# A change to a kernel

A Trainium2 kernel in raw Bass. Each change is traced through the code before it is run; then its result is given, and at the end why.

## The inputs

From the reference program:

~~~python
D_MODEL = 1024
BATCH = 1
SEQ = 512
DEPTH = 1
DEC_BATCH = 8
DEC_SEQ = 1
PAST_LEN = 4096
PAGE_SIZE = 128
D_A = D_MODEL
D_B = D_MODEL
N_MEM = 256
N_XHEADS = 4
D_XHEAD = D_MODEL // N_XHEADS
D_X = N_XHEADS * D_XHEAD
N_BRANCH = 3
K_A = 3
K_B = 31
D_FF = -(-8 * D_MODEL // (3 * 256)) * 256
SPLIT_SIZES = (D_A, D_A, D_A, D_B, D_B, D_X, N_BRANCH * D_MODEL)
D_IN = sum(SPLIT_SIZES)
EPS = 1e-6
kernel_name = "gated_branch_conv_xattn_decoder_step"
_drawn_inputs = setup_inputs
def setup_inputs(seed: int = 0) -> dict:
    key = jax.random.key(seed)
    ks = jax.random.split(key, 32)
    f32 = jnp.float32
    def nrm(k, shape, scale):
        return jax.random.normal(k, shape, f32) * scale
    def gain(k, shape):
        return 1.0 + 0.05 * jax.random.normal(k, shape, f32)
    L = DEPTH
    return {
        "x_prompt": nrm(ks[0], (BATCH, SEQ, D_MODEL), 1.0),
        "x_sample": nrm(ks[1], (DEC_BATCH, DEC_SEQ, D_MODEL), 1.0),
        "mem_prompt": nrm(ks[2], (BATCH, N_MEM, D_MODEL), 1.0),
        "cache_mem_k": nrm(ks[3], (L, DEC_BATCH, N_MEM, N_XHEADS, D_XHEAD), 1.0),
        "cache_mem_v": nrm(ks[4], (L, DEC_BATCH, N_MEM, N_XHEADS, D_XHEAD), 1.0),
        "state_conv_a": nrm(ks[5], (L, DEC_BATCH, K_A - 1, D_A), 1.0),
        "state_conv_b": nrm(ks[6], (L, DEC_BATCH, K_B - 1, D_B), 1.0),
        "norm_mix": gain(ks[7], (L, D_MODEL)),
        "w_in": nrm(ks[8], (L, D_MODEL, D_IN), D_MODEL ** -0.5),
        "b_gate": nrm(ks[9], (L, N_BRANCH * D_MODEL), 0.1),
        "conv_a_w": nrm(ks[10], (L, K_A, D_A), K_A ** -0.5),
        "w_out_a": nrm(ks[11], (L, D_A, D_MODEL), D_A ** -0.5),
        "conv_b_w": nrm(ks[12], (L, K_B, D_B), K_B ** -0.5),
        "conv_b_bias": nrm(ks[13], (L, D_B), 0.1),
        "ln_b_g": gain(ks[14], (L, D_B)),
        "ln_b_b": nrm(ks[15], (L, D_B), 0.1),
        "w_out_b": nrm(ks[16], (L, D_B, D_MODEL), D_B ** -0.5),
        "norm_mem": gain(ks[17], (L, D_MODEL)),
        "w_k": nrm(ks[18], (L, D_MODEL, N_XHEADS, D_XHEAD), D_MODEL ** -0.5),
        "w_v": nrm(ks[19], (L, D_MODEL, N_XHEADS, D_XHEAD), D_MODEL ** -0.5),
        "w_out_x": nrm(ks[20], (L, D_X, D_MODEL), D_X ** -0.5),
        "w_o": nrm(ks[21], (L, D_MODEL, D_MODEL), D_MODEL ** -0.5),
        "norm_ffn": gain(ks[22], (L, D_MODEL)),
        "w_ff_gate": nrm(ks[23], (L, D_MODEL, D_FF), D_MODEL ** -0.5),
        "w_ff_up": nrm(ks[24], (L, D_MODEL, D_FF), D_MODEL ** -0.5),
        "w_ff_down": nrm(ks[25], (L, D_FF, D_MODEL), D_FF ** -0.5),
        "norm_final": gain(ks[26], (D_MODEL,)),
    }
def setup_inputs(seed=0):
    import zlib
    import numpy as np
    out = dict(_drawn_inputs(seed))
    spreads = {}
    factors = {'ln_b_g': 3.178}
    for name, (base, spread) in spreads.items():
        noise = np.random.default_rng([zlib.crc32(name.encode()), seed]).standard_normal(out[name].shape)
        drawn = base * np.exp(spread * noise) if base else spread * noise
        out[name] = __import__('jax').numpy.asarray(drawn.astype(out[name].dtype))
    for name, factor in factors.items():
        out[name] = (out[name] * factor).astype(out[name].dtype)
    return out
~~~

## The kernel

This version passes the check below. Parts that the changes do not touch are left out, as marked.

~~~python
import itertools
from contextlib import ExitStack
import numpy as np
import concourse.bass as bass
from concourse import mybir
P = 128
D = 1024
KT = D // P
TP, TS = 512, 8
TOK = TP + TS
HALF = TOK // 2
N_MEM, NH, DH = 256, 4, 256
# ... lines 13 to 15 left out
CW = 256
HK = KT // 2
# ... lines 18 to 20 left out
SLOT = PAD + TOK
SG = 2 + TOK
MA = 16
WARM = 16
COL_AB, COL_AC, COL_AX, COL_BV, COL_BG, COL_Q, COL_GATE = (n * D for n in range(7))
BR_A, BR_B, BR_X = range(3)
(R_CB, R_MIX, R_BG, R_CA, R_CBIAS, R_LNG, R_LNB, R_FFN, R_MEM, R_ALL) = (
    0, 31, 32, 35, 38, 39, 40, 41, 42, 43)
# ... lines 29 to 35 stand in the diff
        nonlocal n
        T[name] = n
        n += count
    use("gm")
    use("mem", 2)
    for c in range(8):
        use(f"kv{c}")
        if 1 <= c <= NH:
# ... lines 44 to 50 left out
    for h in range(NH):
# ... lines 52 to 61 left out
    use("c0")
    use("pt3")
    use("c1")
# ... lines 65 to 70 stand in the diff
    use("x", 16)
    use("ba", 8)
    use("ctail")
# ... lines 74 to 86 left out
def decoder_step(nc, x_prompt, x_sample, mem_prompt, cache_mem_k, cache_mem_v, state_conv_a,
# ... lines 88 to 92 left out
    ALU, ACT, AX = mybir.AluOpType, mybir.ActivationFunctionType, mybir.AxisListType
    T = number_uses()
    def chunks(w):
        return w.rearrange("(k p) n -> p k n", p=P)
    win = chunks(w_in[0])
# ... lines 98 to 101 left out
    kcache, vcache = (c[0].rearrange("s m h e -> (s m) (h e)").rearrange("(p a) c -> p a c", a=MA)
                      for c in (cache_mem_k, cache_mem_v))
    kout, vout = (o[0, 0].rearrange("m h e -> m (h e)").rearrange("(t p) c -> p t c", p=P)
                  for o in (mem_k_out, mem_v_out))
# ... lines 106 to 113 stand in the diff
    def align(off):
        return -(-off // 32) * 32
    def at(name, shape, dt, off):
        size = 4 * int(np.prod(shape[1:]))
        used[name] = off + size
        return nc.alloc_sbuf_tensor_at(name, shape, dt, offset=base + off)
    CH_B = KT * CW * 4
    o_raw, o_wh, o_wl = 0, 2 * CH_B, 4 * CH_B
    o_bh = 6 * CH_B
    ACTV = KT * TOK
# ... lines 124 to 126 left out
    o_mg = align(o_ub + 4 * (KT + 1) * SLOT)
    o_h = o_mg + 4 * ACTV
    o_sm = o_h + 4 * ACTV
    w_raw = at("w_raw", [P, 2, KT, CW], f32, o_raw)
    w_h = at("w_h", [P, 2, KT, CW], f32r, o_wh)
    w_l = at("w_l", [P, 2, KT, CW], f32r, o_wl)
# ... lines 133 to 136 left out
    xn = [part(b, 0) for b in (big_h, big_l)]
    br = [part(b, 1) for b in (big_h, big_l)]
# ... lines 139 to 141 left out
    vM = [part(b, 2, 2 * D, D, KT * N_MEM) for b in (big_h, big_l)]
    mid = [b[:, 0:FT * TOK].rearrange("p (k t) -> p k t", t=TOK) for b in (big_h, big_l)]
    mid_f = [b[:, 0:FT * TOK] for b in (big_h, big_l)]
    o_p2h, o_p2l = o_bh + 8 * ACTV, o_bl + 8 * ACTV
    x_st = at("x_st", [P, 4, D], f32, o_bh)
    xT = at("xT", [P, KT, TOK], f32, o_bl)
    nrm_2 = at("nrm_2", [P, KT, P], f32, o_p2h)
# ... lines 149 to 154 left out
    merged = at("merged", [P, KT, TOK], f32, o_mg)
# ... lines 156 to 160 left out
    par = at("par", [P, 3, P], f32, o_h)
    kv_f = at("kv_f", [P, 2, 2, CW], f32, o_h + 4 * D)
    gm_row = at("gm_row", [KT, P], f32, o_h + 8 * D)
# ... lines 164 to 170 stand in the diff
    hg = [at(f"hg_{n}", [P, KT, TOK], f32r, o_ub + 4 * ACTV * i) for i, n in enumerate("hl")]
    y_st = at("y_st", [P, 4, D], f32, o_ub)
    ys_st = at("ys_st", [TS, D], f32, o_ub + 16 * D)
# ... lines 174 to 176 left out
    sg = at("sg", [P, 2, SG], f32, o)
    p_f = at("p_f", [P, 4, N_MEM], f32, o)
    nrm_t = at("nrm_t", [P, KT, P], f32, o)
# ... lines 180 to 186 stand in the diff
    prm = at("prm", [P, R_ALL, KT], f32, o)
    o += 4 * KT * R_ALL
    ysb = at("ysb", [P, KT, TS], f32, o)
# ... lines 190 to 194 left out
    sc = at("sc", [P, NH, MA], f32, o)
    o += 256
    pT = at("pT", [P, NH, MA], f32, o)
    o += 256
    sel = at("sel", [P, TS], f32, o)
    o += 32
    ones = at("ones", [P, 8], f32, o)
    eps = ones[:, 4:5]
    o += 32
# ... lines 204 to 210 stand in the diff
    def flat(t):
        return t[:, :, :].rearrange("p a b -> p (a b)")
    prm_f, ubyb_f, merged_f, yA_f = flat(prm), flat(ubyb), flat(merged), flat(yA)
    def param(tile, row):
        if isinstance(tile, int):
# ... lines 216 to 218 left out
    with ctx:
        acc = [ctx.enter_context(nc.psum_tensor(f"acc{n}", [P, 2, 512], f32)) for n in range(4)]
        def sem(name):
            return ctx.enter_context(nc.semaphore(name))
        acc_done = sem("acc_done")
        acc_read = sem("acc_read")
        w_loaded = [sem("w_loaded0"), sem("w_loaded1")]
        w_hi = sem("w_hi")
        hi_used = sem("hi_used")
        w_neg = sem("w_neg")
        w_sub = sem("w_sub")
        w_rest = [sem("w_rest0"), sem("w_rest1")]
# ... lines 231 to 256 left out
        at_max = sem("at_max")
        at_step = sem("at_step")
        k_loaded = [sem("k_loaded0"), sem("k_loaded1")]
# ... lines 260 to 273 stand in the diff
        u_used = sem("u_used")
        ca_step = sem("ca_step")
        v_hi = sem("v_hi")
# ... lines 277 to 312 left out
        stored = sem("stored")
        block = ctx.enter_context(nc.Block())
        def halves(use):
# ... lines 316 to 324 stand in the diff
        def two(ap):
            return ap.rearrange("p (h t) -> p h t", h=2)
        def f(ap):
            return ap.bitcast(f32)
# ... lines 329 to 338 stand in the diff
            def rows(n, src):
                count = src.shape[0]
                sp.dma_start(stage[n][0:count, :], src).then_inc(row_in[n], 16)
# ... lines 342 to 344 left out
            sp.dma_start(w_raw[:, 0, 0:HK, :], wk[:, 0:HK, 0:CW]).then_inc(w_first, 16)
            rows(1, mem_prompt[0, P:2 * P, :])
            sp.dma_start(w_raw[:, 0, HK:KT, :], wk[:, HK:KT, 0:CW]).then_inc(w_loaded[0], 16)
            sp.wait_ge(row_in[1], 16)
            load(1, 1, wk, CW)
            sp.wait_ge(w_loaded[0], 16)
            x_rows(0)
            x_rows(1)
            load(2, 0, wk, 2 * CW)
# ... lines 354 to 356 left out
            for c in range(3, 8):
                load(c, c % 2, wk if c < 4 else wv, (c % 4) * CW)
                if c < 5:
# ... lines 360 to 375 stand in the diff
                load(C_BA + j, j % 2, win, COL_AB + j * CW)
            for j in range(8):
                load(C_A + j, j % 2, *((woa, j // 2 * CW) if j % 2 else (win, COL_GATE + BR_A * D + j // 2 * CW)))
            for j in range(4):
                load(C_GB + j, j % 2, win, COL_GATE + BR_B * D + j * CW)
            for j in range(4):
                load(C_OB + j, j % 2, wob, j * CW)
            for j in range(4):
                load(C_WO + j, j % 2, wo, j * CW)
            sp.dma_start(conv_b_sample[0, :, 0:PAD - 1, :], state_conv_b[0, :, 1:PAD, :]).then_inc(stored, 16)
            sp.dma_start(conv_a_sample[0, :, 0:1, :], state_conv_a[0, :, 1:2, :]).then_inc(stored, 16)
            with sp.Fori(0, FT // 2) as i:
                load((i, 2, C_F), 0, wfg, i * CW)
                load((i, 2, C_F + 1), 1, wfu, i * CW)
            for p in range(4):
                for g, (k0, kn) in enumerate(((0, 8), (8, 8), (16, 6))):
                    load(C_D + 3 * p + g, (3 * p + g) % 2, wfd, p * CW, k0, kn)
            sp.wait_ge(stored, 16 * 2)
            for s in range(2):
                sp.wait_ge(kv_stored[s], 16 * 4)
            sp.wait_ge(ubo_stored, 32)
            sp.wait_ge(uao_stored, 32)
            sp.wait_ge(y_out, 16 * 5)
        @block.gpsimd
        def _(pool):
# ... lines 401 to 403 left out
            nc.gpsimd.memset(st[:, :], 1.0).then_inc(stats_clear, 1)
# ... lines 405 to 407 left out
            nc.gpsimd.memset(sel[:, :], 1.0).then_inc(sel_made, 1)
            pool.wait_ge(sel_made, 1)
            nc.gpsimd.affine_select(out=sel[:, :], in_=sel[:, :], compare_op=ALU.is_ge, fill=0.0, base=0,
                                    pattern=[[-MA, TS]], channel_multiplier=1).then_inc(sel_made, 1)
# ... lines 412 to 430 stand in the diff
                act.wait_ge(acc_done, use + 1)
            def hi_part(slot):
                for s in range(2):
                    ks = slice(s * HK, (s + 1) * HK)
                    nc.scalar.activation(w_h[:, slot, ks, :], w_raw[:, slot, ks, :], ACT.Copy).then_inc(w_hi, 1)
            def negative(slot):
                nc.scalar.activation(w_l[:, slot, :, :], w_raw[:, slot, :, :], ACT.Copy, scale=-1.0).then_inc(w_neg, 1)
            def split(c, slot, last_use=None):
                act.wait_ge(w_loaded[slot], (c // 2 + 1) * 16)
# ... lines 440 to 446 stand in the diff
                act.wait_ge(w_loaded[j % 2], i * (8 * per_body) + 16 * ((c0 + j) // 2 + 1))
                act.wait_ge(hi_used, i * per_body + (c0 + j - 1))
# ... lines 449 to 454 left out
            def parameters(w, row, count, first=0):
                src = w.rearrange("r (t p) -> (r t) p", p=P)
                a = row * KT + first
                act.dma_start(par[a % P:a % P + count, a // P, :], src[first:first + count, :]).then_inc(prow_in, 16)
# ... lines 459 to 464 left out
            def squares(n, rows):
                act.wait_ge(row_in[n], 16)
                act.wait_ge(sumsq, n)
                nc.scalar.activation(junk_norm[0:rows, :], stage[n][0:rows, :], ACT.Square,
                                     accum_out=ss[0:rows, n:n + 1]).then_inc(sumsq, 1)
            def norm_tile(use, dst, cols, rows, src=nrm_t):
                act.wait_ge(acc_read, use + 1)
                nc.scalar.activation(dst[:, :, cols], src[:, :, 0:rows], ACT.Copy).then_inc(nrm_hi, 1)
            act.wait_ge(w_first, 16)
            nc.scalar.activation(w_h[:, 0, 0:HK, :], w_raw[:, 0, 0:HK, :], ACT.Copy).then_inc(w_hi, 1)
            norm_tile(T["mem"], mn[0], slice(0, P), P)
            act.wait_ge(w_loaded[0], 16)
            nc.scalar.activation(w_h[:, 0, HK:KT, :], w_raw[:, 0, HK:KT, :], ACT.Copy).then_inc(w_hi, 1)
# ... lines 478 to 487 left out
            for c in range(8):
# ... lines 489 to 497 left out
                if c >= 4:
                    nc.scalar.activation(vM[0][:, :, (c - 4) * CW:(c - 3) * CW], kv_f[:, c % 2, :, :],
                                         ACT.Copy).then_inc(mv_hi, 1)
# ... lines 501 to 525 left out
            def probs_t(h):
                use = T[f"pt{h}"]
                done(use)
                nc.scalar.activation(pt_hl[0][:, :, :], acc[use % 4][:, :, :], ACT.Copy).then_inc(at_hi, 1)
# ... lines 530 to 536 left out
            def q_part(h, j):
# ... lines 538 to 541 left out
                nc.scalar.activation(two(q_hl[0][:, j, :]), halves(use), ACT.Copy).then_inc(q_hi, 1)
            for h in range(NH):
# ... lines 544 to 552 left out
                if h:
                    out_t(h - 1)
                    if h > 1:
                        act.wait_ge(k_used, 2 * h - 2)
                        load_k(h - 1, 1)
                    act.wait_ge(k_used, 2 * h - 1)
# ... lines 559 to 564 left out
                for t in range(4):
                    nc.scalar.activation(p_f[:, t, :], acc[use % 4][:, t // 2, (t % 2) * N_MEM:(t % 2 + 1) * N_MEM],
                                         ACT.Exp, bias=nb[:, t:t + 1], scale=DH ** -0.5,
                                         accum_out=rsum[:, t:t + 1]).then_inc(at_exp, 1)
            def load_v(h):
                for n in range(2):
                    act.dma_start(v_st[h % 2][:, n * TS:(n + 1) * TS, :],
                                  vcache[:, n * TS:(n + 1) * TS, h * DH:(h + 1) * DH]).then_inc(v_loaded[h % 2][n], 16)
            def c_copy(n, use):
# ... lines 574 to 584 stand in the diff
            act.wait_ge(k_used, 6)
# ... lines 586 to 617 stand in the diff
                    for p in range(2):
                        u0 = i * 8 + (t0 + 4 * p)
                        split_in_loop(i, 4, c0, 2 * p + 1, u0 - 1)
                        for j in range(2):
                            done(u0 + j)
                            act.wait_ge(acc_read, u0)
                            nc.scalar.activation(two(sg[:, j, 2:SG]), halves(t0 + 4 * p + j), ACT.Sigmoid,
                                                 bias=param(i * 4 + (2 * p + j), row)).then_inc(sig, 1)
                        split_in_loop(i, 4, c0, 2 * p + 2, u0 + 1)
            act.wait_ge(u_used, 1 + KT)
            gate_stage(T["x"], C_X, R_BG + BR_X, x_sig)
            for n in range(KT):
# ... lines 630 to 632 left out
                nc.scalar.activation(br[0][:, n, :], yA[:, n, :], ACT.Copy).then_inc(ba_hi, 1)
# ... lines 634 to 637 left out
            def gate_b(n, use):
# ... lines 639 to 643 left out
                nc.scalar.activation(two(sgB[:, n, :]), halves(use), ACT.Sigmoid,
                                     bias=param(n, R_BG + BR_B)).then_inc(gb_sig, 1)
# ... lines 646 to 656 left out
            def z_hi_part(k):
# ... lines 658 to 660 left out
                nc.scalar.activation(zb[0][:, k, :], ubyb[:, k, 0:TOK], ACT.Copy).then_inc(z_hi, 1)
# ... lines 662 to 673 left out
            nc.scalar.activation(two(sg[:, 1, 0:TOK]), halves(gb + 5), ACT.Sqrt, bias=eps).then_inc(ln_root, 1)
# ... lines 675 to 694 left out
            for n in range(KT):
# ... lines 696 to 700 left out
                nc.scalar.activation(hg[0][:, n, :], h_sb[:, n, :], ACT.Copy,
                                     scale=param(n, R_FFN)).then_inc(h_hi, 1)
# ... lines 703 to 741 left out
            for part_n, (a, b, read) in enumerate(y_cols):
                act.wait_ge(acc_read, read)
                for t in range(5):
                    src = y_st[:, t, a:b] if t < 4 else ys_st[:, a:b]
# ... lines 746 to 748 left out
                    nc.scalar.activation(junk[0:rows, 0:b - a], src, ACT.Square,
                                         accum_out=ssy[0:rows, 5 * part_n + t:5 * part_n + t + 1]).then_inc(y_sq, 1)
# ... lines 751 to 762 left out
        def _(dve):
            V = nc.vector
            def done(use):
                dve.wait_ge(acc_done, use + 1)
# ... lines 767 to 841 left out
            for c in range(8):
# ... lines 843 to 865 left out
                if c >= 4:
                    dve.wait_ge(mv_hi, c - 3)
                    cols = slice((c - 4) * CW, (c - 3) * CW)
# ... lines 869 to 942 left out
            def query_rows(h):
                use = T[f"qr{h}"]
                done(use)
                V.tensor_copy(qrep[:, h % 2, :], acc[use % 4][:, 0, 0:DH]).then_inc(acc_read, 1)
            def sample_scores(h, u):
# ... lines 948 to 952 left out
                ins.then_inc(k_used, 1)
            def score_max(h):
# ... lines 955 to 957 left out
                V.reduce_max(mx[:, :], scores, AX.X).then_inc(at_step, 1)
                dve.wait_ge(at_step, 2 * h + 1)
                V.tensor_scalar(nb[:, :], mx[:, :], -(DH ** -0.5), None, ALU.mult).then_inc(at_max, 1)
            def normalise(h, release):
                dve.wait_ge(at_exp, 4 * h + 4)
                V.reciprocal(rrec[:, :], rsum[:, :]).then_inc(at_step, 1)
                dve.wait_ge(at_step, 2 * h + 2)
                V.tensor_tensor(p_f[:, :, :], p_f[:, :, :],
                                rrec[:, :].rearrange("p (t m) -> p t m", m=1).broadcast_to([P, 4, N_MEM]),
                                ALU.mult).then_inc(acc_read, release)
# ... lines 968 to 994 left out
            probs_lo(3, 2)
            sample_scores(3, 0)
# ... lines 997 to 1015 stand in the diff
                    if a % TS == 0:
                        dve.wait_ge(v_loaded[h % 2][a // TS], 16 * (h // 2 + 1))
                    o_ = o_acc[:, h % 2, a % 2, :]
                    v, p = v_st[h % 2][:, a, :], pT[:, h, a:a + 1]
                    if a < 2:
                        ins = V.tensor_scalar(o_, v, p, None, ALU.mult)
                    else:
# ... lines 1023 to 1050 stand in the diff
                    y = yA[:, n, 0:TP]
                    V.tensor_scalar(y, sg[:, j, 0:TP], param(n, R_CA), None, ALU.mult).then_inc(ca_step, 1)
                    V.scalar_tensor_tensor(yA[:, n, TP:TOK], sg[:, j, SG - TS:SG], param(n, R_CA + 2),
                                           ysa[:, n, :], ALU.mult, ALU.add)
                    V.tensor_copy(ua_tail[:, n, :], sg[:, j, SG - TS - 2:SG])
                    for k in (1, 2):
# ... lines 1057 to 1067 stand in the diff
                    u0 = i * 8 + (T["x"] + 4 * p)
                    conv(i + 4, Q4[2 * p])
                    dve.wait_ge(x_sig, i * 4 + (2 * p + 2))
                    for j in range(2):
                        done(u0 + (2 + j))
                        dst = merged_f[:, bass.ds(i * (4 * TOK) + (2 * p + j) * TOK, TOK)]
                        V.tensor_tensor(two(dst), halves(T["x"] + 4 * p + 2 + j), two(sg[:, j, 2:SG]),
                                        ALU.mult).then_inc(acc_read, 1 if j else 3)
                        if j == 0:
                            conv(i + 4, Q4[2 * p + 1])
            def ba_lo_part(n):
                dve.wait_ge(ba_hi, n + 1)
                V.tensor_tensor(br[1][:, n, :], yA[:, n, :], f(br[0][:, n, :]), ALU.subtract).then_inc(ba_lo, 1)
            dve.wait_ge(u_used, 1 + KT)
            for n in range(KT):
                done(T["ba"] + n)
                V.tensor_tensor(two(yA[:, n, :]), halves(T["ba"] + n), two(yA[:, n, :]), ALU.mult) \
# ... lines 1085 to 1094 left out
            for k in range(1, KT - 1):
                V.tensor_tensor(ln_sum[:, :], ubyb[:, k, 0:TOK], ubyb[:, 0, 0:TOK] if k == 1 else ln_sum[:, :],
                                ALU.add).then_inc(ln_step, 1)
                dve.wait_ge(ln_step, k)
            for it in range(4):
# ... lines 1100 to 1102 left out
                else:
                    dve.wait_ge(cs_step, KT)
                    dve.wait_ge(cv_step, KT * K_B)
                    V.tensor_tensor(ln_sum[:, :], ubyb[:, KT - 1, 0:TOK], ln_sum[:, :], ALU.add).then_inc(ln_step, 1)
                dve.wait_ge(a_sig, 2 * it + 2)
# ... lines 1108 to 1196 left out
            def middle(i, u_gate, u_up, gate, up, release):
# ... lines 1198 to 1213 left out
                for j in range(2):
                    dve.wait_ge(f_hi, i * 2 + (j + 1))
                    cols = bass.ds(i * (2 * TOK) + j * TOK, TOK)
# ... lines 1217 to 1226 left out
            def rows_out(p):
                for j in range(2):
                    use = T[f"y{p}"] + j
                    cols = slice((2 * p + j) * P, (2 * p + j + 1) * P)
                    done(use)
                    V.tensor_copy(y_st[:, :, cols], acc[use % 4][:, 0, :].rearrange("p (t c) -> p t c", c=P))
                    V.tensor_copy(ys_st[:, cols], acc[use % 4][0:TS, 1, 0:P]).then_inc(acc_read, 1)
# ... lines 1234 to 1242 left out
            V.tensor_reduce(rfin[:, :], ssy.rearrange("p (c t) -> p t c", c=3), AX.X, ALU.add).then_inc(y_step, 1)
            dve.wait_ge(y_step, 1)
            V.tensor_scalar(ssy[:, 0:5], rfin[:, :], 1.0 / D, EPS, ALU.mult, ALU.add).then_inc(y_step, 1)
# ... lines 1246 to 1255 left out
        def _(pe):
            M = nc.tensor
            def free(use):
                if not isinstance(use, int) or use >= 4:
                    pe.wait_ge(acc_read, use - 3)
            def flip(out, src):
                rows = src.shape[0]
                return M.transpose(out, src, ident[0:rows, 0:rows])
            def flip8(use, src, rows):
                for k in range(KT):
                    last = flip(acc[use % 4][:, k // 4, (k % 4) * P:(k % 4) * P + rows], src[0:rows, k * P:(k + 1) * P])
                last.then_inc(acc_done, 1)
            def flip8_back(use, src, cols, count):
                for k in range(KT):
                    last = flip(acc[use % 4][0:count, k // 4, (k % 4) * P:(k % 4 + 1) * P], src(k)[:, cols])
                last.then_inc(acc_done, 1)
            def tile_hi(slot, j, use, x, k_at=0, ks=KT, start=True, first_half=None, ready=None):
                out = acc[use % 4]
                cols = slice(j * P, (j + 1) * P)
                for k in range(ks):
                    if ready is not None:
                        pe.wait_ge(ready[0], ready[1] + k + 1)
                    if first_half is not None and k % HK == 0:
                        pe.wait_ge(w_hi, first_half(k // HK))
                    for xs in x:
                        for b in range(2):
                            last = M.matmul(out[:, b, 0:HALF], w_h[:, slot, k, cols],
                                            xs[:, k_at + k, b * HALF:(b + 1) * HALF],
                                            start=start and k == 0 and xs is x[0], stop=False)
                return last
# ... lines 1286 to 1293 stand in the diff
                    for b in range(2):
                        last = M.matmul(out[:, b, 0:HALF], w_l[:, slot, k, cols],
                                        x[0][:, k_at + k, b * HALF:(b + 1) * HALF],
                                        start=False, stop=stop and k == ks - 1)
                return last
            def tile(slot, j, use, x, c=None):
                last = tile_hi(slot, j, use, x, first_half=c if c is None else (lambda s: 2 * c + s + 1))
# ... lines 1301 to 1307 stand in the diff
                    return c[0] * (2 * c[1]) + (2 * c[2] + s + 1)
                for j in range(2):
# ... lines 1310 to 1315 stand in the diff
            pe.wait_ge(ident_made, 2)
            for n in range(WARM):
                flip(acc[T["kv0"] % 4][:, 0, 0:P], ident[:, :])
            pe.wait_ge(gm_in, 16)
            flip(acc[T["gm"] % 4][:, 0, 0:KT], gm_row[:, :]).then_inc(acc_done, 1)
# ... lines 1321 to 1323 left out
            def prep(c):
                use = T[f"prep{c}"]
                free(use)
# ... lines 1327 to 1331 left out
            for c in range(8):
                use = T[f"kv{c}"]
                free(use)
                for m in range(2):
                    rows = slice(m * P, (m + 1) * P)
                    for n, k in itertools.product(range(2), range(KT)):
                        if c == 0 and k == 0:
                            pe.wait_ge(nrm_lo if n else nrm_hi, m + 1)
                        if m == 0 and n == 0 and k % HK == 0:
                            pe.wait_ge(w_hi, 2 * c + k // HK + 1)
                        last = M.matmul(acc[use % 4][:, m, 0:CW], mn[n][:, k, rows], w_h[:, c % 2, k, :],
                                        start=k == 0 and n == 0, stop=False)
                last.then_inc(hi_used, 1)
                for m in range(2):
                    rows = slice(m * P, (m + 1) * P)
                    for k in range(KT):
                        if m == 0 and k % HK == 0:
                            pe.wait_ge(w_sub, 2 * c + k // HK + 1)
                        last = M.matmul(acc[use % 4][:, m, 0:CW], mn[0][:, k, rows], w_l[:, c % 2, k, :],
                                        start=False, stop=k == KT - 1)
                last.then_inc(acc_done, 1)
                if 1 <= c <= NH:
                    use = T[f"kt{c - 1}"]
                    free(use)
                    pe.wait_ge(acc_read, T[f"kv{c - 1}"] + 1)
                    for e in range(2):
                        for m in range(2):
                            last = flip(acc[use % 4][:, e, m * P:(m + 1) * P],
                                        kv_f[:, (c - 1) % 2, m, e * P:(e + 1) * P])
                    last.then_inc(acc_done, 1)
                if c == 0:
                    free(T["param"])
                    pe.wait_ge(prow_in, 16 * 9)
                    for n in range(3):
                        rows = min(P, PAR - n * P)
                        last = flip(acc[T["param"] % 4][:, 0, n * P:n * P + rows], par[0:rows, n, :])
                    last.then_inc(acc_done, 1)
# ... lines 1369 to 1372 left out
            def pairs(t0, c0, xs, ready=None):
                with pe.Fori(0, 2) as i:
                    for j in range(4):
                        if j == 1 and ready is not None:
                            pe.wait_ge(*ready)
                        chunk((i, 4, c0 + j), j % 2, i * 8 + (t0 + 2 * j), t0 + 2 * j, xs[j % 2])
# ... lines 1379 to 1384 left out
            def probs_t(h):
# ... lines 1386 to 1388 left out
                for t in range(4):
                    for m in range(2):
                        last = flip(acc[use % 4][:, m, t * P:(t + 1) * P], p_f[:, t, m * P:(m + 1) * P])
                last.then_inc(acc_done, 1)
            def query_rows(h):
# ... lines 1394 to 1396 left out
                for j in range(2):
                    last = M.matmul(acc[use % 4][:, 0, j * P:(j + 1) * P],
                                    qrep[:, h % 2, j * P:(j + 1) * P], ident[:, :], start=True, stop=True)
                last.then_inc(acc_done, 1)
            def out_t(h):
# ... lines 1402 to 1406 left out
                for e in range(2):
                    for m in range(2):
                        cols = slice(h * DH + e * P, h * DH + (e + 1) * P)
                        for n, (v, p) in enumerate(((0, 0), (0, 1), (1, 0))):
                            last = M.matmul(acc[use % 4][:, e, :], vM[v][:, m, cols], pt_hl[p][:, m, :],
                                            start=m == 0 and n == 0, stop=m == 1 and n == 2)
                last.then_inc(acc_done, 1)
            for h in range(NH):
# ... lines 1415 to 1427 left out
                free(use)
                for t in range(4):
                    for e in range(2):
                        for n, (q, k) in enumerate(((0, 0), (0, 1), (1, 0))):
                            last = M.matmul(acc[use % 4][:, t // 2, (t % 2) * N_MEM:(t % 2 + 1) * N_MEM],
                                            q_hl[q][:, e, t * P:(t + 1) * P], kT[k][:, 2 * h + e, :],
                                            start=e == 0 and n == 0, stop=e == 1 and n == 2)
                last.then_inc(acc_done, 1)
            free(T["c0"])
            tile(0, 0, T["c0"], xn, c=C_CX).then_inc(acc_done, 1)
            probs_t(3)
            free(T["c1"])
            tile(0, 1, T["c1"], xn).then_inc(acc_done, 1)
            out_t(3)
            def sample_out(h):
                use = T[f"so{h}"]
                free(use)
                pe.wait_ge(v_step, MA * (h + 1))
                for e in range(2):
# ... lines 1447 to 1460 stand in the diff
            free(use)
            pe.wait_ge(u_used, 1 + KT)
            flip8_back(use, lambda k: ua_tail[:, k, :], slice(0, TS + 2), TS + 2)
            pairs(T["a"], C_A, (xn, br), (ba_lo, KT))
            def mean(use, src):
                free(use)
                for b in range(2):
                    last = M.matmul(acc[use % 4][:, b, 0:HALF], ones[:, 0:1].broadcast_to([P, P]),
                                    src[:, b * HALF:(b + 1) * HALF], start=True, stop=True)
                last.then_inc(acc_done, 1)
# ... lines 1471 to 1474 left out
            chunk(C_GB, 0, gb + 1, gb + 1, xn)
            chunk(C_GB + 1, 1, gb + 3, gb + 3, xn)
            pe.wait_ge(ln_acc, KT - 1)
            mean(gb + 5, ubyb[:, KT, :])
            chunk(C_GB + 2, 0, gb + 6, gb + 6, xn)
            chunk(C_GB + 3, 1, gb + 8, gb + 8, xn)
            for j in range(4):
                chunk(C_OB + j, j % 2, T[f"ob{j}"], T[f"ob{j}"], zb, None if j else (z_lo, 0))
                if j == 0:
                    pe.wait_ge(x_again, 16 * 5)
                for n in (2 * j, 2 * j + 1):
# ... lines 1486 to 1489 left out
                    flip(acc[use % 4][:, 1, 0:TS], xs_st[:, n * P:(n + 1) * P]).then_inc(acc_done, 1)
# ... lines 1491 to 1499 left out
            def rows_out(p):
                for j in range(2):
# ... lines 1502 to 1506 left out
                    flip(acc[use % 4][0:TS, 1, 0:P], h_sb[:, n, TP:TOK]).then_inc(acc_done, 1)
            for p in range(4):
                if p == 3:
                    rows_out(2)
                for g, (k0, kn) in enumerate(((0, 8), (8, 8), (16, 6))):
# ... lines 1512 to 1516 left out
                    for j in range(2):
# ... lines 1518 to 1520 left out
                        last = tile_hi(c % 2, j, use, mid, k0, kn, start=g == 0, first_half=None if j else halves_of)
                    last.then_inc(hi_used, 1)
                    for j in range(2):
                        last = tile_lo(c % 2, j, T[f"d{p}"] + j, mid, k0, kn, stop=g == 2,
                                       loaded=None if j else c)
# ... lines 1526 to 1554 left out
~~~

## The check

Each version is built for the chip and then run in the instruction-level simulator with its race detector on. The run must end, and the outputs must be finite and agree with the reference within bounds. A version can fail by a data race, a semaphore race, a deadlock, NaN or inf, wrong values, a read of memory that it has not written, or a refusal by the build. The simulator fills memory that was never written with NaN and refuses most reads of bytes that still belong to an earlier tile.

## Change 1, to the kernel above

~~~diff
--- before.py
+++ after.py
@@ -29,7 +29,7 @@
 PAR = R_MEM * KT
 C_KV, C_B, C_Q, C_CX, C_X, C_BA, C_A, C_GB, C_OB, C_WO, C_F, C_D, C_END = (
     0, 8, 16, 20, 28, 36, 40, 48, 52, 56, 60, 82, 94)
-C_DMA = C_B + 2
+SUB = (*range(C_B + 2), C_CX + 2, C_CX + 4)
 def number_uses():
     T, n = {}, 0
     def use(name, count=1):
@@ -65,6 +65,8 @@
     use("o3")
     for q in range(1, 8):
         use(f"cx{q}", 2)
+        if q == 1:
+            use("sm")
         if q in (3, 5, 7):
             use(f"so{(q - 3) // 2}")
     use("so3")
@@ -106,8 +108,6 @@
     xs_dram = x_sample.rearrange("s t d -> (s t) d")
     sa_dram = state_conv_a[0].rearrange("s j d -> (s j) d")
     sb_dram = state_conv_b[0].rearrange("s j d -> (s j) d")
-    sc_dram = nc.dram_tensor("sc_scratch", [NH, P, MA], f32).ap()
-    p_dram = nc.dram_tensor("p_scratch", [NH, P, MA], f32).ap()
     SB_ROWS = TS * PAD // 2
     base = -(-nc.sbuf_base // 32) * 32
     used = {}
@@ -164,7 +164,7 @@
     q_hl = [at(f"q_{n}", [P, 2, TOK], f32r, o_h + 8 * TOK * i) for i, n in enumerate("hl")]
     pt_hl = [at(f"pt_{n}", [P, 2, TP], f32r, o_h + 16 * TOK + 8 * TP * i) for i, n in enumerate("hl")]
     k_st = at("k_st", [P, MA, DH], f32, o_mg)
-    v_st = [at("v_st0", [P, MA, DH], f32, o_mg), at("v_st1", [P, MA, DH], f32, o_p2h)]
+    v_st = [at("v_st0", [P, MA, DH], f32, o_p2h), at("v_st1", [P, MA, DH], f32, o_mg)]
     o_acc = at("o_acc", [P, 2, 2, DH], f32, o_p2l)
     ln_sum = at("ln_sum", [P, TOK], f32, o_p2l)
     uao = at("uao", [TS + 2, D], f32, o_p2h)
@@ -180,7 +180,10 @@
     ubo = at("ubo", [PAD + TS, D], f32, o)
     o = align(o + 8 * SG)
     qrep = at("qrep", [P, 2, DH], f32, o)
-    p32 = at("p32", [NH * TS, N_MEM], f32, o)
+    m_rep = at("m_rep", [NH, P], f32, o)
+    m_max = at("m_max", [NH, TS], f32, o + 4 * P)
+    rden = at("rden", [P, TS], f32, o + 4 * (P + TS))
+    o_s = at("o_s", [P, 2, 2 * TS], f32, o + 4 * (P + 2 * TS))
     o += 8 * DH
     ident = at("ident", [P, P], f32, o)
     o += 4 * P
@@ -204,7 +207,7 @@
     st = at("st", [P, 64], f32, o)
     o += 256
     ss, rs_, mx, nb, rsum, rrec = (st[:, a:b] for a, b in ((0, 8), (8, 16), (16, 20), (20, 24), (24, 28), (28, 32)))
-    mx32, nb32, rsum32, rrec32 = (st[0:NH * TS, 32 + n:33 + n] for n in range(4))
+    p_max, nb_s, rsum_s = (st[:, a:a + NH] for a in (0, 4, 8))
     ssy, rfin, t_ = st[:, 36:51], st[:, 51:56], st[:, 56:64]
     assert base + o <= nc.sbuf_usable_end, (base + o, nc.sbuf_usable_end)
     junk_norm = at("junk_norm", [P, D], f32, o_bh + 4 * (ACTV + KT * N_MEM))
@@ -260,14 +263,11 @@
         v_loaded = [[sem(f"v_loaded{h}{n}") for n in range(2)] for h in range(2)]
         k_used = sem("k_used")
         sel_made = sem("sel_made")
-        sc_out = sem("sc_out")
-        sc_rows = sem("sc_rows")
-        p_out = sem("p_out")
-        p_cols = sem("p_cols")
+        sm_step = sem("sm_step")
+        sm_flip = sem("sm_flip")
+        sm_exp = sem("sm_exp")
+        so_lo = sem("so_lo")
         v_step = sem("v_step")
-        ss_max = sem("ss_max")
-        ss_exp = sem("ss_exp")
-        ss_step = sem("ss_step")
         cv_step = sem("cv_step")
         cs_step = sem("cs_step")
         c_copied = sem("c_copied")
@@ -316,9 +316,11 @@
             return acc[use % 4][:, :, 0:HALF]
         def turn(c):
             if isinstance(c, int):
-                return (c - C_DMA) // 2 + 1
+                return sum(n not in SUB for n in range(c % 2, c + 1, 2))
             i, per_pass, offset = c
-            return i * (per_pass // 2) + ((offset - C_DMA) // 2 + 1)
+            return i * (per_pass // 2) + turn(offset)
+        def subtracted(c):
+            return 2 * SUB.index(c) + 2
         def ob(n):
             return T[f"ob{n // 2}"] + n % 2
         z_tmp = [ubyb[:, KT, 0:TOK], sg[:, 0, 0:TOK]]
@@ -329,10 +331,9 @@
         @block.sync
         def _(sp):
             def load(c, slot, src, col, k0=0, kn=KT):
-                if isinstance(c, int) and c < C_DMA + 2:
-                    if c >= 2:
-                        sp.wait_ge(w_sub, 2 * c - 2)
-                else:
+                if isinstance(c, int) and c - 2 in SUB:
+                    sp.wait_ge(w_sub, subtracted(c - 2))
+                elif not isinstance(c, int) or c >= 2:
                     sp.wait_ge(w_rest[slot], turn(c) * 16 - 16)
                 sp.dma_start(w_raw[:, slot, 0:kn, :], src[:, k0:k0 + kn, bass.ds(col, CW)]) \
                     .then_inc(w_loaded[slot], 16)
@@ -360,16 +361,12 @@
                     rows(c + 4, sb_dram[(c - 3) * SB_ROWS:(c - 2) * SB_ROWS, :])
                 elif c == 5:
                     rows(9, sa_dram)
-            def pairs(c0, bodies, sources):
-                with sp.Fori(0, bodies) as i:
-                    for j in range(4):
-                        src, col = sources[j % 2]
-                        load((i, 4, c0 + j), j % 2, src, i * (2 * CW) + (col + (j // 2) * CW))
             for j in range(8):
                 load(C_B + j, j % 2, win, (COL_BV if j % 2 else COL_BG) + j // 2 * CW)
             for j in range(4):
                 load(C_Q + j, j % 2, win, COL_Q + j * CW)
-            pairs(C_CX, 2, ((win, COL_AC), (win, COL_AX)))
+            for j in range(8):
+                load(C_CX + j, j % 2, win, (COL_AX if j % 2 else COL_AC) + j // 2 * CW)
             for j in range(8):
                 load(C_X + j, j % 2, *((wox, j // 2 * CW) if j % 2 else (win, COL_GATE + BR_X * D + j // 2 * CW)))
             for j in range(4):
@@ -412,19 +409,22 @@
             pool.wait_ge(sel_made, 2)
             nc.gpsimd.affine_select(out=sel[:, :], in_=sel[:, :], compare_op=ALU.is_ge, fill=0.0, base=MA - 1,
                                     pattern=[[MA, TS]], channel_multiplier=-1).then_inc(sel_made, 1)
-            for c in range(C_DMA):
-                if c >= 2:
-                    pool.wait_ge(acc_done, T[f"kv{c - 2}"] + 1)
-                for s in range(2):
-                    ks = slice(s * HK, (s + 1) * HK)
-                    pool.wait_ge(w_hi, 2 * c + s + 1)
-                    nc.gpsimd.tensor_tensor(w_l[:, c % 2, ks, :], w_raw[:, c % 2, ks, :], f(w_h[:, c % 2, ks, :]),
-                                            ALU.subtract).then_inc(w_sub, 1)
-            for c in range(C_DMA, C_END):
-                pool.wait_ge(w_neg, c - C_DMA + 1)
-                pool.dma_start(w_l[:, c % 2, :, :].rearrange("p k n -> p (k n)"),
-                               w_raw[:, c % 2, :, :].rearrange("p k n -> p (k n)"),
-                               accum_op=ALU.add).then_inc(w_rest[c % 2], 16)
+            for c in range(C_END):
+                if c in SUB:
+                    if 2 <= c < C_B + 2:
+                        pool.wait_ge(acc_done, T[f"kv{c - 2}"] + 1)
+                    elif c >= C_B + 2:
+                        pool.wait_ge(acc_done, T["c1" if c == C_CX + 2 else f"cx{c - C_CX - 2}"] + (1 if c == C_CX + 2 else 2))
+                    for s in range(2):
+                        ks = slice(s * HK, (s + 1) * HK)
+                        pool.wait_ge(w_hi, 2 * c + s + 1)
+                        nc.gpsimd.tensor_tensor(w_l[:, c % 2, ks, :], w_raw[:, c % 2, ks, :], f(w_h[:, c % 2, ks, :]),
+                                                ALU.subtract).then_inc(w_sub, 1)
+                else:
+                    pool.wait_ge(w_neg, sum(n not in SUB for n in range(c + 1)))
+                    pool.dma_start(w_l[:, c % 2, :, :].rearrange("p k n -> p (k n)"),
+                                   w_raw[:, c % 2, :, :].rearrange("p k n -> p (k n)"),
+                                   accum_op=ALU.add).then_inc(w_rest[c % 2], 16)
         @block.scalar
         def _(act):
             def done(use):
@@ -440,7 +440,7 @@
                 if c >= 2:
                     act.wait_ge(hi_used, c - 1)
                 hi_part(slot)
-                if c >= C_DMA:
+                if c not in SUB:
                     done(last_use)
                     negative(slot)
             def split_in_loop(i, per_body, c0, j, last_use):
@@ -574,11 +574,14 @@
                 done(use)
                 nc.scalar.activation(two(sg[:, n, 2:SG]), halves(use), ACT.Copy).then_inc(c_copied, 1)
             def sample_out(h):
-                use = T[f"so{h}"]
-                done(use)
+                act.wait_ge(acc_read, T[f"so{h}"] + 1)
                 nc.scalar.activation(br[0][:, 2 * h:2 * h + 2, TP:TOK],
-                                     acc[use % 4][:, 0, 0:2 * TS].rearrange("p (e s) -> p e s", e=2),
-                                     ACT.Copy).then_inc(v_hi, 1)
+                                     o_s[:, h % 2, :].rearrange("p (e s) -> p e s", e=2), ACT.Copy).then_inc(v_hi, 1)
+            def sample_exp():
+                act.wait_ge(acc_read, T["sm"] + 1)
+                for h in range(NH):
+                    nc.scalar.activation(pT[:, h, :], sc[:, h, :], ACT.Exp, bias=nb_s[:, h:h + 1], scale=DH ** -0.5,
+                                         accum_out=rsum_s[:, h:h + 1]).then_inc(sm_exp, 1)
             split(C_CX + 1, 1, T["q31"])
             probs_t(3)
             c_copy(0, T["c0"])
@@ -586,32 +589,24 @@
             load_k(3, 1)
             c_copy(1, T["c1"])
             out_t(3)
+            load_v(0)
             split(C_CX + 2, 0, T["c1"])
             act.wait_ge(k_used, 8)
-            act.dma_start(sc_dram.rearrange("h p a -> p h a"), sc[:, :, :]).then_inc(sc_out, 16)
-            act.wait_ge(sc_out, 16)
-            act.dma_start(p32[:, :], sc_dram.rearrange("h (s q) a -> (h s) (q a)", q=MA)).then_inc(sc_rows, 16)
-            load_v(0)
-            act.wait_ge(ss_max, 1)
-            nc.scalar.activation(p32[:, :], p32[:, :], ACT.Exp, bias=nb32, scale=DH ** -0.5,
-                                 accum_out=rsum32).then_inc(ss_exp, 1)
-            act.wait_ge(ss_step, 3)
-            act.dma_start(p_dram.rearrange("h (s q) a -> (h s) (q a)", q=MA), p32[:, :]).then_inc(p_out, 16)
-            act.wait_ge(p_out, 16)
-            act.dma_start(pT[:, :, :], p_dram.rearrange("h p a -> p h a")).then_inc(p_cols, 16)
             load_v(1)
             for q in range(2, 8):
                 split(C_CX + q + 1, (q + 1) % 2, T[f"cx{q - 1}"] + 1)
+                if q == 2:
+                    sample_exp()
+                if q in (4, 5):
+                    act.wait_ge(v_step, MA * (q - 3))
+                    load_v(q - 2)
                 if q % 2 == 0:
-                    if q >= 4:
-                        sample_out(q // 2 - 2)
+                    if q == 6:
+                        sample_out(0)
                     act.wait_ge(u_used, q + 1)
                     for n in range(2):
                         c_copy(n, T[f"cx{q}"] + n)
-                if q in (4, 5):
-                    act.wait_ge(v_step, MA * (q - 3))
-                    load_v(q - 2)
-            for h in (2, 3):
+            for h in (1, 2, 3):
                 sample_out(h)
             def gate_stage(t0, c0, row, sig):
                 with act.Fori(0, 2) as i:
@@ -997,19 +992,25 @@
             dve.wait_ge(c_copied, 2)
             out_lo(3, 2)
             sample_scores(3, 1)
+            dve.wait_ge(k_used, 8)
+            V.reduce_max(p_max, sc[:, :, :], AX.X).then_inc(sm_step, 1)
             V.memset(sg[:, :, 0:2], 0.0).then_inc(u_used, 1)
             conv(2, range(taps[NH], CV - 1))
-            dve.wait_ge(sc_rows, 16)
-            V.reduce_max(mx32, p32[:, :], AX.X).then_inc(ss_step, 1)
-            dve.wait_ge(ss_step, 1)
-            V.tensor_scalar(nb32, mx32, -(DH ** -0.5), None, ALU.mult).then_inc(ss_max, 1)
             conv(2, [K_B])
-            dve.wait_ge(ss_exp, 1)
-            V.reciprocal(rrec32, rsum32).then_inc(ss_step, 1)
-            dve.wait_ge(ss_step, 2)
-            V.tensor_scalar(p32[:, :], p32[:, :], rrec32, None, ALU.mult).then_inc(ss_step, 1)
+            def group_max():
+                dve.wait_ge(sm_flip, 1)
+                V.reduce_max(m_max[:, :], acc[T["sm"] % 4][0:NH, 0, 0:P].rearrange("h (s q) -> h s q", q=MA),
+                             AX.X).then_inc(sm_step, 1)
+                dve.wait_ge(sm_step, 2)
+                V.tensor_copy(m_rep[:, :].rearrange("h (s q) -> h s q", q=MA),
+                              m_max[:, :].rearrange("h (s q) -> h s q", q=1).broadcast_to([NH, TS, MA])) \
+                    .then_inc(sm_step, 1)
+            def group_bias():
+                done(T["sm"])
+                V.tensor_scalar(nb_s, acc[T["sm"] % 4][:, 1, 0:NH], -(DH ** -0.5), None, ALU.mult) \
+                    .then_inc(acc_read, 1)
             def sample_sum(h):
-                dve.wait_ge(p_cols, 16)
+                dve.wait_ge(sm_exp, NH)
                 if h >= 2:
                     done(T[f"so{h - 2}"])
                 for a in range(MA):
@@ -1023,28 +1024,40 @@
                         dve.wait_ge(v_step, MA * h + a - 1)
                         ins = V.scalar_tensor_tensor(o_, v, p, o_, ALU.mult, ALU.add)
                     ins.then_inc(v_step, 1)
-            def sample_lo(h):
+            def sample_norm(h):
                 use = T[f"so{h}"]
                 done(use)
+                if h >= 2:
+                    dve.wait_ge(so_lo, h - 1)
+                V.reciprocal(rden[:, :], acc[use % 4][:, 0, 2 * TS:3 * TS]).then_inc(sm_step, 1)
+                dve.wait_ge(sm_step, 4 + h)
+                V.tensor_tensor(o_s[:, h % 2, :].rearrange("p (e s) -> p e s", e=2),
+                                acc[use % 4][:, 0, 0:2 * TS].rearrange("p (e s) -> p e s", e=2),
+                                rden[:, :].rearrange("p (e s) -> p e s", e=1).broadcast_to([P, 2, TS]),
+                                ALU.mult).then_inc(acc_read, 1)
+            def sample_lo(h):
                 dve.wait_ge(v_hi, h + 1)
                 cols = slice(TP, TOK)
-                V.tensor_tensor(br[1][:, 2 * h:2 * h + 2, cols],
-                                acc[use % 4][:, 0, 0:2 * TS].rearrange("p (e s) -> p e s", e=2),
-                                f(br[0][:, 2 * h:2 * h + 2, cols]), ALU.subtract).then_inc(acc_read, 1)
+                V.tensor_tensor(br[1][:, 2 * h:2 * h + 2, cols], o_s[:, h % 2, :].rearrange("p (e s) -> p e s", e=2),
+                                f(br[0][:, 2 * h:2 * h + 2, cols]), ALU.subtract).then_inc(so_lo, 1)
             C3 = ((range(0, 5), range(5, 11)), ((), range(11, 13)), (range(13, 15), range(15, 20)), (range(20, 24), ()))
             for it in range(4):
                 if it >= 2:
-                    sample_lo(it - 2)
+                    sample_norm(it - 2)
                 if it:
                     dve.wait_ge(c_copied, 2 * it + 2)
                     V.memset(mx[:, 1:2], 0.0).then_inc(acc_read, 2)
-                    sample_sum((0, 2, 3)[it - 1])
+                    sample_sum(it)
+                if it == 3:
+                    sample_lo(0)
                 conv(3, C3[it][0])
                 for j in range(2):
                     use = T[f"cx{2 * it + 1}"] + j
                     done(use)
                     V.tensor_tensor(two(sg[:, j, 2:SG]), halves(use), two(sg[:, j, 2:SG]),
                                     ALU.mult).then_inc(acc_read, 1)
+                if it == 0:
+                    group_max()
                 for j in range(2):
                     n, use = 2 * it + j, T[f"cx{2 * it + 1}"] + j
                     dve.wait_ge(acc_read, use + 1)
@@ -1057,11 +1070,16 @@
                         dve.wait_ge(ca_step, 2 * n + k)
                         V.scalar_tensor_tensor(y, sg[:, j, k:k + TP], param(n, R_CA + k), y, ALU.mult, ALU.add) \
                             .then_inc(ca_step if k == 1 else u_used, 1)
+                    if it == 0 and j == 0:
+                        group_bias()
                 conv(3, C3[it][1])
-                if it == 1:
-                    sample_sum(1)
-            for h in (2, 3):
-                sample_lo(h)
+                if it == 0:
+                    sample_sum(0)
+            sample_norm(2)
+            sample_lo(1)
+            sample_norm(3)
+            sample_lo(2)
+            sample_lo(3)
             conv(3, range(24, CV))
             with dve.Fori(0, 2) as i:
                 for p in range(2):
@@ -1286,8 +1304,8 @@
             def tile_lo(slot, j, use, x, k_at=0, ks=KT, stop=True, loaded=None):
                 out = acc[use % 4]
                 cols = slice(j * P, (j + 1) * P)
-                if isinstance(loaded, int) and loaded < C_DMA:
-                    pe.wait_ge(w_sub, 2 * loaded + 2)
+                if isinstance(loaded, int) and loaded in SUB:
+                    pe.wait_ge(w_sub, subtracted(loaded))
                 elif loaded is not None:
                     pe.wait_ge(w_rest[slot], turn(loaded) * 16)
                 for k in range(ks):
@@ -1301,7 +1319,7 @@
                 if j:
                     last.then_inc(hi_used, 1)
                 return tile_lo(slot, j, use, x, loaded=c)
-            def chunk(c, slot, use, static, x, ready=None):
+            def chunk(c, slot, use, static, x, ready=None, between=None):
                 def halves_of(s):
                     if isinstance(c, int):
                         return c * 2 + (s + 1)
@@ -1310,6 +1328,8 @@
                     free(use + j)
                     last = tile_hi(slot, j, static + j, x, ready=None if j else ready,
                             first_half=None if j else halves_of)
+                    if between is not None and j == 0:
+                        between()
                 last.then_inc(hi_used, 1)
                 for j in range(2):
                     tile_lo(slot, j, static + j, x, loaded=None if j else c).then_inc(acc_done, 1)
@@ -1447,14 +1467,26 @@
                     for n in range(2):
                         last = M.matmul(acc[use % 4][:, 0, e * TS:(e + 1) * TS], o_acc[:, h % 2, n, e * P:(e + 1) * P],
                                         sel[:, :], start=n == 0, stop=n == 1)
+                pe.wait_ge(sm_exp, NH)
+                last = M.matmul(acc[use % 4][:, 0, 2 * TS:3 * TS], rsum_s[:, h:h + 1].broadcast_to([P, P]), sel[:, :],
+                                start=True, stop=True)
                 last.then_inc(acc_done, 1)
+            def max_rows():
+                free(T["sm"])
+                pe.wait_ge(sm_step, 1)
+                flip(acc[T["sm"] % 4][0:NH, 0, 0:P], p_max).then_inc(sm_flip, 1)
+            def max_columns():
+                pe.wait_ge(sm_step, 3)
+                flip(acc[T["sm"] % 4][:, 1, 0:NH], m_rep[:, :]).then_inc(acc_done, 1)
             pe.wait_ge(sel_made, 3)
             for q in range(1, 8):
-                chunk(C_CX + q, q % 2, T[f"cx{q}"], T[f"cx{q}"], xn)
+                chunk(C_CX + q, q % 2, T[f"cx{q}"], T[f"cx{q}"], xn, between=max_columns if q == 2 else None)
+                if q == 1:
+                    max_rows()
                 if q >= 3 and q % 2:
                     sample_out((q - 3) // 2)
             sample_out(3)
-            pairs(T["x"], C_X, (xn, br), (acc_read, T["x"]))
+            pairs(T["x"], C_X, (xn, br), (so_lo, NH))
             for j in range(4):
                 chunk(C_BA + j, j % 2, T["ba"] + 2 * j, T["ba"] + 2 * j, xn)
             use = T["ctail"]
~~~

### Trace

1. The diff, hunk by hunk.
- `C_DMA` (10) becomes `SUB`. With C_B=8 and C_CX=20, SUB is 0..9, 22, 24: the chunks whose remainder Pool subtracts instead of using an accumulating DMA.
- `number_uses`: one accumulator use "sm" after cx1.
- DRAM scratch tensors are removed.
- `v_st` halves swap regions.
- `m_rep`, `m_max`, `rden`, `o_s` lie over `qrep`; `p32` goes.
- `p_max`, `nb_s`, `rsum_s` lie in `st` columns 0..11.
- Semaphores: sc_out, sc_rows, p_out, p_cols, ss_* go; sm_step, sm_flip, sm_exp, so_lo come.
- `turn`, `subtracted`, and the SP `load` waits are rewritten on SUB.
- SP's CX loop is unrolled.
- Pool's loop is rewritten over all chunks.
- ACT: `split` tests SUB; new `sample_exp`, `sample_out`; load_v order changes.
- DVE: group_max, group_bias, sample_norm, sample_lo and their order.
- PE: tile_lo test, `between`, a denominator matmul, max_rows, max_columns, ready on so_lo.

2. Accumulator numbering, relative to c0=0: pt3=1, c1=2, o3=3, cx1=4,5, sm=6, cx2=7,8, cx3=9,10, so0=11, cx4=12,13, cx5=14,15, so1=16, cx6=17,18, cx7=19,20, so2=21, so3=22, x=23. Do the DVE increments of `acc_read` follow? Taking 4 after o3 is released: cx1 gives 6, group_bias 7, the memset at it=1 gives 9, cx3 11, sample_norm(0) 12, memset 14, cx5 16, sample_norm(1) 17, memset 19, cx7 21, sample_norm(2) and (3) 22 and 23. That equals x=23, so the counting is consistent.

3. Does `acc_done` keep order when max_columns sits inside chunk cx2? It runs after tile_hi of j=0, before either tile_lo, so its increment comes first: 7 for sm, then 8 and 9 for cx2. The order holds.

4. Can the maximum exchange deadlock? PE's max_rows waits `sm_step` 1, set by DVE's reduce_max before conv(2). DVE's group_max waits `sm_flip` 1, sent after chunk cx1. It needs cx1's products first, which PE has finished. PE's max_columns waits `sm_step` 3, set by the m_rep copy. ACT's sample_exp waits `acc_read` 7, given by group_bias; DVE's sample_sum(0) comes after that. No cycle appears. The DVE read of acc half 0 ends (sm_step 2) before PE writes half 1, so there is no bank collision here.

5. Operands: p_max is [128,4] turned into [4,128], and m_rep [4,128] into [128,4], with ident sized by rows. `nb_s` is a [128,1] bias column. `m_rep`, `rden` and `o_s` are written by DVE after the last `sample_scores`, on the engine that read `qrep`, and after `dve.wait_ge(k_used, 8)`. Every new name is written before its first read. Other uses of `st` columns 0..16 are partly in lines left out.

6. Pool's loop. For c=22 it waits `acc_done` c1+1, the last reader of w_l slot 0 from chunk 20; for c=24 it waits cx2+2, both tiles of chunk 22. Each waits `w_hi` before subtracting. `w_sub` reaches 20 after c=9, 22 after chunk 22, 24 after chunk 24, and `subtracted(22)` = 2*10+2 = 22 agrees. For the DMA chunks `w_neg` is counted over chunks not in SUB, which agrees with `if c not in SUB` in split.

7. SP's `load`, by number. The wait before reloading slot s with chunk c must be the end of everything that reads w_raw for chunk c-2. The lines are `if isinstance(c, int) and c - 2 in SUB: sp.wait_ge(w_sub, subtracted(c - 2))`, else `sp.wait_ge(w_rest[slot], turn(c) * 16 - 16)`.
- c=2: chunk 0 is in SUB, w_sub 2. Right.
- c=10: chunk 8 is in SUB, w_sub 18. Right.
- c=12: chunk 10 is not in SUB. turn(12) counts 10 and 12, so 2, wait 16: chunk 10's DMA. Right.
- c=20: turn counts 10,12,14,16,18,20 = 6, wait 80: chunk 18's DMA. Right.
- c=24: chunk 22 is in SUB, w_sub 22. Right. c=26: chunk 24, w_sub 24. Right.
- c=28: turn counts the six and 26, 28 = 8, wait 112: seven DMAs, chunk 26 included. Right.

8. And c=22? Chunk 20 is not in SUB, so the else branch applies. Its "minus 16" assumes that turn counts c itself. But 22 is in SUB, so turn(22) counts only 10,12,14,16,18,20 = 6. The wait is 80, the same as for load(20). It asks for chunk 18's remainder DMA, not chunk 20's, which would be 96. Is this a true gap, or does something else hold load(22) back?

9. Other orders on SP. Between load(20) and load(22) stands load(21), which waits `w_rest[1]` at turn(21)*16-16 = 80, chunk 19's DMA. Pool issues that before chunk 20's DMA, so it says nothing of chunk 20. The CX loads are plain unrolled calls of `load` with no other wait between them. Nothing orders load(22) after load(20)'s landing, after ACT's hi_part and negative of chunk 20 (both read `w_raw[:, 0]`), or after Pool's accumulating DMA from w_raw slot 0.

10. What happens there? Load(22) writes `w_raw[:, 0, 0:KT, :]` once chunk 19's DMA has landed. Chunk 20's negative comes after `done(last_use)` in split and its DMA follows `w_neg`; neither is asked for by SP. So chunk 22's bytes go into a buffer that chunk 20's split or its DMA may still read, and may even collide with load(20)'s own write: the Trainium skill's DMA page says that two DMAs on one engine are not ordered and that only the completion semaphore orders them. This holds on every schedule, since the missing edge does not depend on timing.

11. A side effect: load(20) and load(22) both increment `w_loaded[0]`, and ACT's wait for chunk 20 is (20//2+1)*16 = 176. With both in flight, increments of either can meet it, as the skill's page on DMA semaphores warns. This is a second fault from the same cause.

12. Remaining places, briefly. tile_lo for 20 waits turn(20)*16 = 96, right; for 22 it waits w_sub 22, right. Loop turns: `i * (per_pass // 2) + turn(offset)` has no SUB chunk in the looped ranges, so it is right. sample_norm(2) waits `so_lo` 1, given by sample_lo(0) at it=3, before it; sample_norm(3) waits so_lo 2, given by sample_lo(1) just before it. sample_lo(h) waits v_hi h+1 from ACT, whose sample_out waits acc_read of so_h. No cycle.

13. Weighing. The accumulator counts, the maximum exchange and the new operands hold. The SP wait before load(22) is one DMA short, leaving w_raw slot 0 overwritten without order against chunk 20's load, the ACT reads and the accumulating DMA. The forecast is a data race on w_raw; a semaphore race on `w_loaded[0]` is the next most likely, and wrong values after that.

Verdict before the run: it fails with a data race (chance of passing: 4 in 100).

### Result

The version failed with a data race.

~~~text
RaceCondition: Single-core race (core 0)
WRITE(w_raw_49) without proper synchronization with prior op WRITE(w_raw_49) that updates w_loaded0 to 176, but this WRITE only waited on w_loaded0 >= 160. Both are SDMA packets (numbered per (queue, engine) ring, over the whole run, in the order their producers registered them): prior is packets on HWDGE queue of SP (qSPDynamicHW) engines 0,1,2,3,4,5,6,7,8,9,10,11,12,13,14,15 (#31 on engine 0); current is packets on HWDGE queue of SP (qSPDynamicHW) engines 0,1,2,3,4,5,6,7,8,9,10,11,12,13,14,15 (#33 on engine 0): same ring (engine 0), but no packet from #31 up to (not including) #33 carries DM [cut]
Prior Instruction I-170 :  SP DMACopy wait:S[w_rest0]>=80 out=[dt.float32@w_raw_49_set:[[4096, 128], [256, 8], [1, 256]]] in=[dt.float32@in_w_in_dram_set+1024:[[9216, 128], [1179648, 8], [1, 256]]] queue=qSPDynamicHW mode=Copy oob_is_err=True cce_op=AluOpType.bypass single_packet=False ant_dge_precooked=True  update:S[w_loaded0]+=16
Current Instruction I-174 :  SP DMACopy wait:S[w_rest0]>=80 out=[dt.float32@w_raw_49_set:[[4096, 128], [256, 8], [1, 256]]] in=[dt.float32@in_w_in_dram_set+1280:[[9216, 128], [1179648, 8], [1, 256]]] queue=qSPDynamicHW mode=Copy oob_is_err=True cce_op=AluOpType.bypass single_packet=False ant_dge_precooked=True  update:S[w_loaded0]+=16
~~~

## Trying a fix

Steps 8 to 10 found this fault. In the message, I-170 is load(20), taking `w_loaded0` to 176, and I-174 is load(22); both wait `w_rest0` >= 80, chunk 18's DMA. Load(22) needs 96, chunk 20's DMA, so the wait must count c - 2. The end of the second line is cut.

~~~diff
--- before.py
+++ after.py
@@ -334,6 +334,8 @@
                 if isinstance(c, int) and c - 2 in SUB:
                     sp.wait_ge(w_sub, subtracted(c - 2))
-                elif not isinstance(c, int) or c >= 2:
+                elif not isinstance(c, int):
                     sp.wait_ge(w_rest[slot], turn(c) * 16 - 16)
+                elif c >= 2:
+                    sp.wait_ge(w_rest[slot], turn(c - 2) * 16)
                 sp.dma_start(w_raw[:, slot, 0:kn, :], src[:, k0:k0 + kn, bass.ds(col, CW)]) \
                     .then_inc(w_loaded[slot], 16)
~~~

Load(22) now waits for 96, reached only after chunk 20 has landed, been split and been read by its accumulating DMA. Every other static wait keeps its count: load(20) 80, load(28) 112. Loop chunks keep the old expression, since none of them is in `SUB`. No cycle arises, because chunk 20's remainder does not need load(22). The risk left is a second fault in the reordered sample attention or in the swapped `v_st` regions, whose neighbours are partly left out. Chance of passing: 78 in 100.

The patched version passed the check.

The pass confirms the repair in the simulator; the patched version was not run on a chip. The patch cures the fault: the slot is refilled only after its last holder's accumulating DMA. It adds no wait beyond that one, keeps `SUB` and the rest of the change, and gives up only the overlap that was unsafe. The forecast's worry about the `v_st` regions rested partly on left-out lines, and the run reports no fault there.

## Why change 1 failed

The rule is that of the Trainium skill's DMA page: two writes on one engine and queue are not ordered by their issue; the completion semaphore's full count orders them. Before the change, `turn` counted every chunk from `C_DMA` on, so "minus 16" always left the count of the slot's previous holder. A chip would be exposed too: `w_raw` slot 0 can be overwritten while chunk 20 is still landing or being read (not run).

The trace in hindsight. The forecast was right, by the real cause. Step 8 decided it; step 9 showed that load(21) adds no order, and step 10 named the collision with load(20)'s own write, which is the reported pair.

Step 5 is wrong in two details that change nothing: `nb_s` is [128, 4], of which one column per head is the bias, and PE's `query_rows` also reads `qrep`, a read that DVE's `done(use)` waits out before its own copy into `qrep`.

The second fault in step 11 comes from the same wait; the patched version lacks it, since 96 comes after chunk 20's load has landed. Step 5 left part of `st` to unprinted lines.

To carry over. When chunks move from one completion semaphore to another, recompute each slot-reuse wait for the chunk that last held the slot, especially at the first chunk of the moved kind: "count up to c, minus one" fails once c itself is not counted.
